# A change to a kernel

A Trainium2 kernel in Tile. Each change is traced through the code before it is run; then its result is given, and at the end why.

## The inputs

From the reference program:

~~~python
D_MODEL = 1024
BATCH = 1
SEQ = 512
DEPTH = 1
CONF_DIM = D_MODEL
CONF_KERNEL = 31
SSM_EXPAND = 2
SSM_INNER = SSM_EXPAND * D_MODEL
SSM_HEAD_DIM = 64
SSM_HEADS = SSM_INNER // SSM_HEAD_DIM
SSM_GROUPS = 4
SSM_STATE = 128
SSM_CONV = 5
SSM_CHUNK = 128
SSM_CONV_CH = SSM_INNER + 2 * SSM_GROUPS * SSM_STATE
IN_SPLITS = (2 * CONF_DIM, SSM_INNER, SSM_INNER, SSM_GROUPS * SSM_STATE,
             SSM_GROUPS * SSM_STATE, SSM_HEADS, SSM_HEADS, D_MODEL, D_MODEL)
IN_COLS = sum(IN_SPLITS)
N_EXPERTS = 32
TOP_K = 4
D_FF = D_MODEL
SWIGLU_ALPHA = 1.702
SWIGLU_LIMIT = 7.0
MOE_BLOCK = 128
EPS = 1e-6
kernel_name = "hybrid_conformer_ssd_moe_encoder"
~~~

The reference program's inputs, by name, type and shape:

~~~text
x: float32 [1, 512, 1024]
c: float32 [1, 1024]
ada_w: float32 [1, 1024, 6144]
ada_b: float32 [1, 6144]
norm_mix_g: float32 [1, 1024]
w_in: float32 [1, 1024, 9280]
conf_dw_w: float32 [1, 31, 1024]
conf_dw_b: float32 [1, 1024]
conf_ln_g: float32 [1, 1024]
conf_ln_b: float32 [1, 1024]
conf_out_w: float32 [1, 1024, 1024]
conf_out_b: float32 [1, 1024]
ssm_conv_w: float32 [1, 5, 3072]
ssm_conv_b: float32 [1, 3072]
dt_bias_f: float32 [1, 32]
dt_bias_b: float32 [1, 32]
a_log_f: float32 [1, 32]
a_log_b: float32 [1, 32]
ssm_d: float32 [1, 32]
ssm_norm_g: float32 [1, 2048]
ssm_out_w: float32 [1, 2048, 1024]
w_o: float32 [1, 1024, 1024]
norm_ffn_g: float32 [1, 1024]
router_w: float32 [1, 1024, 32]
router_b: float32 [1, 32]
w_gu: float32 [1, 32, 1024, 2048]
b_gu: float32 [1, 32, 2048]
w_down: float32 [1, 32, 1024, 1024]
b_down: float32 [1, 32, 1024]
final_ada_w: float32 [1024, 2048]
final_ada_b: float32 [2048]
final_norm_g: float32 [1024]
~~~

## The kernel

This version passes the check below. Parts that the changes do not touch are left out, as marked.

~~~python
import math
from contextlib import ExitStack
import concourse.bass as bass
import concourse.tile as tile
from concourse import mybir
from concourse._compat import with_exitstack
F32 = mybir.dt.float32
F32R = mybir.dt.float32r
BF16 = mybir.dt.bfloat16
I32 = mybir.dt.int32
U32 = mybir.dt.uint32
AF = mybir.ActivationFunctionType
ALU = mybir.AluOpType
PSUM = bass.MemoryType.PSUM
DRAM = bass.MemoryType.DRAM
P = 128
T = 512
NT = T // P
D = 1024
KT = D // P
HEADS = 32
HD = 64
NG = 4
HG = HEADS // NG
CONF_K = 31
SSM_K = 5
NE = 32
TOPK = 4
DFF = 1024
EPS = 1e-6
ALPHA = 1.702
LIMIT = 7.0
C_CONF_A, C_CONF_G, C_Z, C_XS, C_B, C_C, C_DT, C_GC, C_GS = (
    0, 1024, 2048, 4096, 6144, 6656, 7168, 7232, 8256)
@with_exitstack
def encoder_layer_kernel(ctx: ExitStack, tc: tile.TileContext, a, out):
    nc = tc.nc
    V, S, G, PE = nc.vector, nc.scalar, nc.gpsimd, nc.tensor
    const = ctx.enter_context(tc.tile_pool(name="const", bufs=1))
    dram = ctx.enter_context(tc.tile_pool(name="dram", bufs=1, space=DRAM))
    def rows_to_all(ap):
        n = ap.shape[-1]
        return bass.AP(tensor=ap.tensor, offset=ap.offset, ap=[[0, P], [1, n]])
    ones = const.tile([P, P], F32, name="ones")
    V.memset(ones, 1.0)
    ident = const.tile([P, P], F32, name="ident")
    upper = const.tile([P, P], F32, name="upper")
    lower = const.tile([P, P], F32, name="lower")
# ... lines 49 to 53 left out
    mhalf = const.tile([P, NT], F32, name="mhalf")
    V.memset(mhalf, -0.5)
    sel = const.tile([2 * HEADS, HEADS], F32R, name="sel")
    V.tensor_add(sel, ident[:2 * HEADS, :HEADS], ident[:2 * HEADS, HEADS:2 * HEADS])
    selw = const.tile([P, HEADS], F32, name="selw")
# ... lines 59 to 62 left out
    dconst = dense.enter_context(tc.tile_pool(name="dconst", bufs=1))
    onesd = dconst.tile([P, P], F32, name="onesd")
    V.memset(onesd, 1.0 / D)
    ps = dense.enter_context(tc.tile_pool(name="ps", bufs=1, space=PSUM, reuse_waits="tile"))
    wp = dense.enter_context(tc.tile_pool(name="wp", bufs=1, reuse_waits="tile"))
    sb = dense.enter_context(tc.tile_pool(name="sb", bufs=1, reuse_waits="tile"))
    sb1 = dense.enter_context(tc.tile_pool(name="sb1", bufs=1, reuse_waits="tile"))
    sb0 = start.enter_context(tc.tile_pool(name="sb0", bufs=1, reuse_waits="tile", side="right"))
    def bank(tag, name, shape=(P, T)):
        bufs = {"mm": 3, "arg": 1, "cv": 1, "ss": 3}[tag]
        return ps.tile(list(shape), F32, tag=tag, bufs=bufs, name=name)
    NWRAW, NWS = 2, 3
    nsplit = [0]
    def wload(src, dims, name):
        raw = wp.tile([P] + dims, F32, tag="raw", bufs=NWRAW, name=name + "_raw")
        nc.sync.dma_start(raw, src)
        return raw, dims, name
    def wsplit(loaded):
        raw, dims, name = loaded
        hi = wp.tile([P] + dims, F32R, tag="hi", bufs=NWS, name=name + "_hi")
        lo = wp.tile([P] + dims, F32R, tag="lo", bufs=NWS, name=name + "_lo")
        S.copy(hi, raw)
        nsplit[0] += 1
        (G if nsplit[0] % 2 == 0 else V).tensor_sub(lo, raw, hi.bitcast(F32))
        return hi, lo
    w_in = a["w_in"][0].rearrange("(k p) n -> p k n", p=P)
    w_so = a["ssm_out_w"][0].rearrange("(j k p) n -> p j k n", p=P, k=KT)
    w_co = a["conf_out_w"][0].rearrange("(k p) n -> p k n", p=P)
    def group_tiles(g):
        return ([("B", g), ("C", g)] + [("X", 4 * g + j) for j in range(4)] + [("Z", 4 * g + j) for j in range(4)])
    NTAPS, SSD_END, TAP0, NADA, ADA0, ADA1, ADA2, NSSD, SPLIT, SSD0, DTP = (
        5, 4, 0, (3, 1, 2), 5, 18, 50, 1.8, (6, 6, 4), 3, 2)
    conf_tiles = [(t, i) for i in range(KT) for t in ("a", "g")]
    def weave(x, y):
        out_, x, y = [], list(x), list(y)
        while x or y:
            if x:
                out_.append(x.pop(0))
            if y:
                out_.append(y.pop(0))
        return out_
# ... lines 104 to 107 left out
        tiles = group_tiles(g)
# ... lines 109 to 113 left out
    def src_of(t):
        kind, i = t
        if kind == "co":
            return w_co[:, :, i * P:(i + 1) * P], [KT, P]
        if kind in ("so", "sp"):
            return w_so[:, 0 if kind == "so" else 1, :, i * P:(i + 1) * P], [KT, P]
        if kind == "dt":
            return w_in[:, :, C_DT:C_DT + 2 * HEADS], [KT, 2 * HEADS]
        c0 = {"a": C_CONF_A, "g": C_CONF_G, "X": C_XS, "Z": C_Z, "B": C_B, "C": C_C, "gc": C_GC, "gs": C_GS}[kind]
        return w_in[:, :, c0 + i * P:c0 + (i + 1) * P], [KT, P]
    loaded, parts, halves, ypart, hpart = {}, {}, {}, {}, {}
    def do_load(n):
        if n < len(seq) and n not in loaded and n not in parts:
            src, dims = src_of(seq[n])
            loaded[n] = wload(src, dims, f"w{seq[n][0]}{seq[n][1]}")
    def do_split(n):
        if n < len(seq) and n not in parts:
            parts[n] = wsplit(loaded.pop(n))
    cin = sb0.tile([KT, P], F32, name="cin")
    nc.sync.dma_start(cin, a["c"][0].rearrange("(k p) -> k p", p=P))
    xt = sb0.tile([P, NT, D], F32, name="xt")
    ada_w, ada_b = a["ada_w"][0], a["ada_b"][0]
    prm0 = sb0.tile([3 * KT, P], F32, name="prm0")
    nc.scalar.dma_start(prm0[0:KT, :], a["norm_mix_g"][0].rearrange("(k p) -> k p", p=P))
    nc.scalar.dma_start(prm0[KT:, :], ada_b[0:2 * D].rearrange("(k p) -> k p", p=P))
    for tt in range(NT):
        nc.sync.dma_start(xt[:, tt, :], a["x"][0, tt * P:(tt + 1) * P, :])
    araws = {}
    for q in range(2):
        for h in range(2):
            for k in range(KT):
                raw = sb0.tile([P, T], F32, tag="araw", bufs=8, name=f"ada{q}{h}_{k}")
# ... lines 146 to 150 left out
    cact = sb0.tile([KT, P], F32, name="cact")
    S.activation(cact, cin, AF.Tanh, scale=0.5)
    V.scalar_tensor_tensor(cact, cact, 1.0, cin, ALU.add, ALU.mult)
    V.tensor_scalar(cact, cact, 0.5, None, ALU.mult)
# ... lines 155 to 157 left out
    cT = const.tile([P, KT], F32, name="cT")
    V.tensor_copy(cT, pc[:, :KT])
    pm0 = dconst.tile([P, 3 * KT], F32, name="pm0")
    V.tensor_copy(pm0, pc[:, 32:56])
    V.tensor_scalar(pm0[:, 2 * KT:], pm0[:, 2 * KT:], 1.0, None, ALU.add)
    ssq = sb0.tile([P, NT], F32, name="ssq")
    rstd = sb0.tile([P, NT], F32, name="rstd")
    junk = sb0.tile([P, D], F32, name="junk")
    for tt in range(NT):
        S.activation(junk, xt[:, tt, :], AF.Square, accum_out=ssq[:, tt:tt + 1])
    S.activation(rstd, ssq, AF.Copy, bias=EPS, scale=1.0 / D)
    G.tensor_tensor(rstd, rstd, mhalf, ALU.pow)
    for tt in range(NT):
        S.activation(xt[:, tt, :], xt[:, tt, :], AF.Copy, scale=rstd[:, tt:tt + 1])
    xTs = []
    for k in range(KT):
        pt = bank("mm", f"xT{k}")
        for tt in range(NT):
            PE.transpose(pt[:, tt * P:(tt + 1) * P], xt[:, tt, k * P:(k + 1) * P], ident)
        xT = sb0.tile([P, T], F32, name=f"xTs{k}")
# ... lines 178 to 181 left out
    uh = [sb.tile([P, T], F32R, tag="U", bufs=16, name=f"uh{k}") for k in range(KT)]
    ul = [sb.tile([P, T], F32R, tag="U", bufs=16, name=f"ul{k}") for k in range(KT)]
    KH = KT // 2
    def u_half(q):
        accs = [sb0.tile([P, T], F32, tag="acc", bufs=4, name=f"acc{q}{h}") for h in range(2)]
# ... lines 187 to 194 left out
        sh1 = const.tile([P, KH], F32, name=f"sh1{q}")
        sg1 = const.tile([P, KH], F32, name=f"sg1{q}")
# ... lines 197 to 199 left out
        for j in range(KH):
            k = q * KH + j
            xT = xTs[k]
            S.activation(uh[k], xT, AF.Identity, scale=sg1[:, j:j + 1], bias=sh1[:, j:j + 1])
            V.tensor_scalar(xT, xT, sg1[:, j:j + 1], sh1[:, j:j + 1], ALU.mult, ALU.add)
            last = V.tensor_sub(ul[k], xT, uh[k].bitcast(F32))
        return last
    def product_part(n, ks, pt):
        t = seq[n]
        hi, lo = parts[n]
        if t[0] == "dt":
            pt = pt[:2 * HEADS]
        for k in ks:
            rh, rl = (hpart[k] if t[0] == "co" else ypart[k] if t[0] == "so" else ypart[KT + k] if t[0] == "sp"
                      else (uh[k], ul[k]))
            PE.matmul(pt, hi[:, k, :], rh, start=(k == 0 and t[0] != "sp"), stop=False)
            PE.matmul(pt, hi[:, k, :], rl, start=False, stop=False)
            PE.matmul(pt, lo[:, k, :], rh, start=False, stop=(k == KT - 1 and t[0] != "so"))
        return pt
# ... lines 219 to 226 left out
    prm1 = sb0.tile([NP1, D], F32, name="prm1")
# ... lines 228 to 230 left out
    prm2 = sb0.tile([6, 3072], F32, name="prm2")
    nc.gpsimd.dma_start(prm2[0:5, :], a["ssm_conv_w"][0])
    nc.gpsimd.dma_start(prm2[5:6, :], a["ssm_conv_b"][0][None, :])
    prm3 = sb0.tile([16, P], F32, name="prm3")
    nc.gpsimd.dma_start(prm3, a["ssm_norm_g"][0].rearrange("(k p) -> k p", p=P))
    dtb = dconst.tile([P, 2, HEADS], F32, name="dtb")
    alog = dconst.tile([P, 2, HEADS], F32, name="alog")
    drow = dconst.tile([P, HEADS], F32, name="drow")
# ... lines 239 to 243 left out
    c2 = dconst.tile([P, 24, 6], F32, name="c2")
# ... lines 245 to 248 left out
    ssm_ng = dconst.tile([P, 16], F32, name="ssm_ng")
    S.copy(ssm_ng, pp[:, 160:176])
    pp = bank("ss", "pp1")
    c1 = dconst.tile([P, KT, NP1], F32, name="c1")
# ... lines 253 to 259 left out
    sbs = mixer.enter_context(tc.tile_pool(name="sbs", bufs=1, reuse_waits="tile", side="right"))
    shared = {"th", "HC", "m1", "lnsum", "lnmu", "araw", "adacc"}
    HCB, DMB = 8, 3
    def w512(tag, bufs, name, dt_=F32):
        return (sb1 if tag in shared else sbs).tile([P, T], dt_, tag=tag, bufs=bufs, name=name)
    def small(name, tag=None):
        return sbs.tile([P, NT, 2, HEADS], F32, tag=tag or name, bufs=2 if tag else 1, name=name)
    def bc4(t):
        return t[:, None].to_broadcast([P, NT, 2, HEADS])
    aneg = sbs.tile([P, 2, HEADS], F32, name="aneg")
    dt, dta, cdec, eA, wst, ddt = (small(n) for n in ("dt", "dta", "cdec", "eA", "wst", "ddt"))
    rsrc = [sbs.tile([64, T], F32, name=f"rsrc{d}") for d in range(2)]
    rcol = [sbs.tile([P, T], F32R, name=f"rcol{d}") for d in range(2)]
    rrow = [[sbs.tile([P, 4, P], F32R, name=f"rrow{j}{d}") for d in range(2)] for j in range(2)]
# ... lines 274 to 325 left out
    def conv5(ps_in, ct):
        acc = w512("cv5", 2, f"v{ct}")
        S.activation(acc, ps_in, AF.Identity, scale=c2[:, ct, 2:3], bias=c2[:, ct, 5:6])
        for k in (0, 1, 3, 4):
            s = k - SSM_K // 2
            lo_, hi_ = max(0, -s), T - max(0, s)
            V.scalar_tensor_tensor(acc[:, lo_:hi_], ps_in[:, lo_ + s:hi_ + s], c2[:, ct, k:k + 1],
                                   acc[:, lo_:hi_], ALU.mult, ALU.add)
        return acc
    def silu2(dst, half):
        t = w512("th", 2, "th")
        S.activation(t, half, AF.Tanh)
        V.scalar_tensor_tensor(dst, t, 1.0, half, ALU.add, ALU.mult)
    def transposes(src, name):
        pt = bank("mm", name)
        for c in range(NT):
            PE.transpose(pt[:, c * P:(c + 1) * P], src[:, c * P:(c + 1) * P], ident)
        return pt, pt.rearrange("p (c n) -> p c n", c=NT)
    grp, gates, merged, tl = {}, {}, [], {}
    hcs, m1s = {}, {}
    m1_d = dram.tile([KT, P, T], F32, name="m1_d")
    gs_d = dram.tile([KT, P, T], F32, name="gs_d")
    ysT_d = dram.tile([16, P, T], F32, name="ysT_d")
    def group(g):
        if g not in grp:
            grp[g] = dict(
                bT=w512("bT", 2, f"bT{g}"), cT=w512("cT", 2, f"cT{g}"),
                btm=sbs.tile([P, NT, P], F32, tag="btm", bufs=2, name=f"btm{g}"),
                x=sbs.tile([P, NT, T], F32, tag="XZ", bufs=3, name=f"xtm{g}"))
        return grp[g]
    def post(t, pt):
# ... lines 357 to 382 left out
        elif kind == "Z":
# ... lines 384 to 387 left out
            if j == 0:
                g["z"] = sbs.tile([P, NT, T], F32, tag="XZ", bufs=3, name=f"z{i // 4}")
            pt2, v = transposes(zc, f"zt{i}")
            th = w512("th", 2, "th")
            S.activation(th, pt2, AF.Tanh, scale=0.5)
            V.scalar_tensor_tensor(g["z"][:, :, j * P:(j + 1) * P], th.rearrange("p (c n) -> p c n", c=NT), 1.0, v,
                                   ALU.add, ALU.mult)
        elif kind == "a":
# ... lines 396 to 398 left out
        elif kind == "g":
            th = w512("th", 2, "th")
            S.activation(th, pt, AF.Tanh, scale=0.5)
            V.scalar_tensor_tensor(hcs[i], th, 1.0, hcs[i], ALU.add, ALU.mult)
            conv_ready.append(i)
        elif kind == "gc":
            sg = w512("th", 2, f"sgc{i}")
            S.activation(sg, pt, AF.Tanh, scale=0.5)
            nc.sync.dma_start(m1_d[i], sg)
        elif kind == "gs":
            sg = w512("th", 2, f"sgs{i}")
            S.activation(sg, pt, AF.Tanh, scale=0.5)
            nc.sync.dma_start(gs_d[i], sg)
        elif kind == "sp":
# ... lines 413 to 415 left out
        elif kind == "co":
# ... lines 417 to 421 left out
            h_, l_ = (tl["mg"].tile([P, T], F32R, tag="Y", bufs=16, name=f"m{j}{i}") for j in "hl")
# ... lines 423 to 426 left out
    def head8(t, c, d, h0):
        return t[:, c, d, h0:h0 + HG, None].to_broadcast([P, HG, HD])
    def v8(t):
        return t.rearrange("p (h e) -> p h e", h=HG)
    def ssd(g):
# ... lines 432 to 434 left out
        H = {}
        todo = [(0, 0), (1, 3), (0, 1), (1, 2), (0, 2), (1, 1)]
        prev = {0: None, 1: None}
        def weighted(d, c):
            xw = w512("xw", 2, f"xw{g}{d}{c}")
            G.tensor_mul(v8(xw), v8(xtm[:, c, :]), head8(wst, c, d, h0))
            return xw
# ... lines 442 to 462 left out
        def args(c, half):
            cs = slice(c * P, (c + 1) * P)
            ex = w512("ex", 2, f"ex{g}{c}{half}")
            for d in (0, 1):
                pg = bank("arg", f"arg{g}{c}{half}{d}")
                rr = rrow[half][d]
                for i in range(4):
                    hh = h0 + 4 * half + i
                    S.activation(rr[0:64, i, :], rsrc[d][:, cs], AF.Copy, scale=selw[0:64, hh:hh + 1])
                PE.matmul(pg, rcol[d][:, cs], rr.rearrange("p h i -> p (h i)"), start=True, stop=True)
                if d == 0:
# ... lines 474 to 477 left out
            dm = sbs.tile([P, 4, P], F32, tag="dm", bufs=DMB, name=f"dm{g}{c}{half}")
            for i in range(4):
                hh = h0 + 4 * half + i
                S.activation(dm[:, i, :], upper, AF.Identity, scale=ddt[:, c, 0, hh:hh + 1],
                             bias=dt[:, c, 1, hh:hh + 1])
            dmf = dm.rearrange("p h i -> p (h i)")
            G.tensor_mul(dmf, dmf, ex)
            return dm
        def begin(c):
            cs = slice(c * P, (c + 1) * P)
            pcb = bank("ss", f"cb{g}{c}")
            PE.matmul(pcb[:, :P], bT[:, cs], cTt[:, cs], start=True, stop=True)
            cb = sbs.tile([P, P], F32, tag="cb", bufs=2, name=f"cb{g}{c}")
            S.copy(cb, pcb[:, :P])
            cbd = sbs.tile([P, 1], F32, tag="cbd", bufs=2, name=f"cbd{g}{c}")
            cbj = sbs.tile([P, P], F32, tag="cbj", bufs=1, name=f"cbj{g}{c}")
            V.scalar_tensor_tensor(cbj, cb, 1.0, ident, ALU.mult, ALU.mult, accum_out=cbd)
            deff = sbs.tile([P, HG], F32, tag="deff", bufs=2, name=f"deff{g}{c}")
            V.scalar_tensor_tensor(deff, dt[:, c, 1, h0:h0 + HG], cbd, drow[:, h0:h0 + HG], ALU.mult, ALU.add)
            return cb, deff
        def carried(c, deff):
            acc = w512("yacc", 2, f"yacc{g}{c}")
            G.tensor_mul(v8(acc), v8(xtm[:, c, :]), deff[:, :, None].to_broadcast([P, HG, HD]))
            cs = slice(c * P, (c + 1) * P)
            for d in (0, 1):
                if (d, c) in H:
                    po = bank("ss", f"po{g}{c}{d}")
                    PE.matmul(po, cTt[:, cs], H[d, c], start=True, stop=True)
                    t1 = w512("t1", 2, f"t1{g}{c}{d}")
                    V.tensor_mul(v8(t1), v8(po), head8(eA, c, d, h0))
                    G.tensor_add(acc, acc, t1)
            return acc
        def masked(dm, cb):
            G.tensor_mul(dm, dm, cb[:, None, :].to_broadcast([P, 4, P]))
        def product(c, half, dm, py):
            for i in range(4):
                h = 4 * half + i
                PE.matmul(py[:, h * HD:(h + 1) * HD], dm[:, i, :], xtm[:, c, h * HD:(h + 1) * HD],
                          start=True, stop=True)
        def gated(c, acc, py):
            z = q["z"]
            V.tensor_add(acc, acc, py)
            V.tensor_mul(acc, acc, z[:, c, :])
            sq = sbs.tile([P, 1], F32, tag="sq", bufs=2, name=f"sq{g}{c}")
            yj = w512("t1", 2, f"yj{g}{c}")
            S.activation(yj, acc, AF.Square, accum_out=sq)
            S.activation(sq, sq, AF.Copy, bias=4 * EPS, scale=1.0 / T)
            G.tensor_tensor(sq, sq, mhalf[:, 0:1], ALU.pow)
            S.activation(acc, acc, AF.Copy, scale=sq)
        def out_(c, acc):
            cs = slice(c * P, (c + 1) * P)
            pt = bank("ss", f"yT{g}{c}")
            for j in range(4):
                PE.transpose(pt[:, j * P:(j + 1) * P], acc[:, j * P:(j + 1) * P], ident)
            yT = w512("yT", 1, f"yT{g}{c}")
            S.copy(yT, pt)
            nc.sync.dma_start(ysT_d[4 * g:4 * g + 4, :, cs].rearrange("k p t -> p k t"),
                              yT.rearrange("p (k t) -> p k t", k=4))
# ... lines 536 to 556 left out
    def conv31():
        m = CONF_K // 2
        for i in range(KT):
# ... lines 560 to 563 left out
            acc = hcs[i]
            S.activation(acc, h, AF.Identity, scale=c1[:, i, m:m + 1], bias=c1[:, i, 31:32])
            for k in range(CONF_K):
                s = k - m
# ... lines 568 to 574 left out
    def conf_norm():
# ... lines 576 to 602 left out
        for tt in range(NT):
            PE.matmul(pv[:, tt:tt + 1], sq_[:, tt * P:(tt + 1) * P], onesd[:, 0:1], start=True, stop=True)
        rs4 = sb1.tile([P, NT], F32, name="lnrs4")
        S.activation(rs4, pv[:, :NT], AF.Copy, bias=EPS)
        G.tensor_tensor(rs4, rs4, mhalf, ALU.pow)
        yield False
        pb = bank("ss", "lnrs")
        for tt in range(NT):
# ... lines 611 to 617 left out
        for i in range(KT):
            t = hcs[i]
            V.tensor_mul(t, t, rs)
            S.activation(t, t, AF.Identity, scale=c1[:, i, 32:33], bias=c1[:, i, 33:34])
            silu2(t, t)
            x1_, x2_ = (tl["hp"].tile([P, T], F32R, name=f"ht{j}{i}") for j in "hl")
# ... lines 624 to 627 left out
    ada_d = dram.tile([48, P], F32, name="ada_d")
    adac = sb1.tile([P, 48], F32, name="adac")
# ... lines 630 to 632 left out
        def columns(i, h, acc):
            pt = bank("ss", f"ada{i}{h}")
            for j in range(4):
                PE.matmul(pt[:, j:j + 1], acc[:, j * P:(j + 1) * P], ones[:, 0:1], start=True, stop=True)
            V.tensor_copy(adac[:, 8 * i + 4 * h:8 * i + 4 * h + 4], pt[:, 0:4])
# ... lines 638 to 674 left out
    def y_parts(k):
        yr = w512("araw", 3, f"yr{k}")
        nc.sync.dma_start(yr, ysT_d[k])
        if k < KT:
            h_, l_ = (tl["mg"].tile([P, T], F32R, tag="Y", bufs=16, name=f"y{j}{k}") for j in "hl")
        else:
            h_, l_ = (sb.tile([P, T], F32R, tag="U", bufs=16, name=f"y{j}{k}") for j in "hl")
        S.activation(h_, yr, AF.Copy, scale=ssm_ng[:, k:k + 1])
        V.scalar_tensor_tensor(l_, yr, ssm_ng[:, k:k + 1], h_.bitcast(F32), ALU.mult, ALU.subtract)
        ypart[k] = (h_, l_)
    def product_of(n):
        t = seq[n]
        if n in early:
            return product_part(n, range(KH, KT), early.pop(n))
        if t[0] == "sp":
            pt = halves.pop(t[1])
        else:
            pt = bank("mm", f"p{t[0]}{t[1]}")
        if t[0] == "so":
            halves[t[1]] = pt
        return product_part(n, range(KT), pt)
    def open_tail():
        tl["g2"] = tl["keep"].tile([P, D], F32, name="row_g2")
        tl["sc"] = sc = tl_stack.enter_context(tc.tile_pool(name="tlc", bufs=1, reuse_waits="tile", side="right"))
        for nm in ("g1", "gv", "sh2"):
            tl[nm] = sc.tile([P, D], F32, name="row_" + nm)
        for nm, i in (("g1", 0), ("sh2", 1), ("gv", 2), ("g2", 3)):
            nc.sync.dma_start(tl[nm], rows_to_all(ada_d[8 * i:8 * i + 8, :].rearrange("a b -> (a b)")))
        g_ = sc.tile([P, D], F32, tag="vtm", bufs=2, name="g_")
        nc.sync.dma_start(g_, rows_to_all(a["norm_ffn_g"][0]))
        V.scalar_tensor_tensor(tl["gv"], tl["gv"], 1.0, g_, ALU.add, ALU.mult)
        V.tensor_scalar(tl["g1"], tl["g1"], 0.5, None, ALU.mult)
    def open_router():
        sc = tl["sc"]
        rw = sc.tile([P, KT, NE], F32, name="rw")
        nc.sync.dma_start(rw, a["router_w"][0].rearrange("(k p) e -> p k e", p=P))
        rb = sc.tile([P, NE], F32, name="rb")
        nc.sync.dma_start(rb, rows_to_all(a["router_b"][0]))
        rr_ = sc.tile([3 * KT, P], F32, tag="rr", bufs=1, name="rrows")
# ... lines 714 to 717 left out
        rc = sc.tile([P, 3, KT], F32, name="rc")
# ... lines 719 to 728 left out
    WOE = 2
    def load_wo():
        k = len(wo_load)
        raw = wr.tile([P, D], F32, tag="wraw", bufs=3, name=f"wraw{k}")
        wo_load.append((nc.sync.dma_start(raw, a["w_o"][0, k * P:(k + 1) * P, :]), raw))
    def split_wo():
        k = len(wo)
        raw = wo_load[k][1]
        hi = (wr if k < WOE else wl).tile([P, D], F32R, name=f"woh{k}")
        lo = (wr if k < WOE else wl).tile([P, D], F32R, name=f"wol{k}")
        S.copy(hi, raw)
        V.tensor_sub(lo, raw, hi.bitcast(F32))
        wo.append((hi, lo))
# ... lines 742 to 746 left out
    slot = 0
    n = 0
    credit = [0.0, 0.0, 0.0]
    def background(ntaps, nssd, nada=2):
        nonlocal conv_live
        for p_ in list(posts):
            if next(p_, "end") == "end":
                posts.remove(p_)
        for j, rate in enumerate((nssd, nada, ntaps)):
            credit[j] += rate
        if not ssds:
            credit[0] = 0.0
        while credit[0] >= 1.0 and ssds:
            credit[0] -= 1.0
            if next(ssds[0], "end") == "end":
                ssds.pop(0)
        while credit[1] >= 1.0:
            credit[1] -= 1.0
            if next(ada, "end") in ("end", False):
                credit[1] = 0.0
        while credit[2] >= 1.0 and conv_live:
            credit[2] -= 1.0
            r = next(conv, "end")
            if r == "end":
                conv_live = False
            if r is not True:
                credit[2] = 0.0
    def ada_rate(n):
        if "keep" in tl:
            return NADA[2] if "taps" in tl else 0
        return NADA[0] if ADA0 < n < ADA1 else NADA[1] if n > ADA2 else 0
    while n < len(seq):
        t = seq[n]
        if t == ("gs", SSD_END):
            while ssds:
                background(NTAPS if n >= TAP0 else 0, 3)
            while posts:
                background(NTAPS if n >= TAP0 else 0, 2)
            mixer.close()
            tl["keep"] = ctx.enter_context(tc.tile_pool(name="keep", bufs=1, reuse_waits="tile", side="right"))
            tl["mg"] = tl_mg.enter_context(tc.tile_pool(name="mg", bufs=1, reuse_waits="tile", side="right"))
            wr = tl_mg.enter_context(tc.tile_pool(name="wr", bufs=1, reuse_waits="tile", side="right"))
            tl["hp"] = tl_hp.enter_context(tc.tile_pool(name="hp", bufs=1, reuse_waits="tile", side="right"))
# ... lines 790 to 799 left out
        if t[0] == "co":
            gates[t[1]] = (w512("m1", 2, f"rm{t[1]}"), w512("th", 2, f"rg{t[1]}"))
            nc.sync.dma_start(gates[t[1]][0], m1_d[t[1]])
            nc.sync.dma_start(gates[t[1]][1], gs_d[t[1]])
        if t[0] == "sp":
            gates[t[1]] = w512("th", 2, f"rg{t[1]}")
            nc.sync.dma_start(gates[t[1]], gs_d[t[1]])
        do_load(n + 3)
# ... lines 808 to 828 left out
    NRAW, NEARLY, NHL, HK = 7, 6, 4, 2
    NS, ND, NSMALL, NOVR = 2, 2, 16, 24
    NB, HB, FIXED = NE + ND, P // 2, 100
    NLARGE = NE - NS - NSMALL
# ... lines 833 to 835 left out
    ovr = keep.tile([1, 2 * NOVR + 2], I32, name="ovr")
    osel = keep.tile([2 * NE, NOVR], F32R, name="osel")
    selb = keep.tile([2 * NE, NB], F32R, name="selb")
    expb = keep.tile([1, NB], I32, name="expb")
    w_0 = keep.tile([P, NS], F32, name="w_0")
    toks_0 = keep.tile([P, NS], I32, name="toks_0")
    w_b = keep.tile([P, NB], F32, name="w_b")
    toks_b = keep.tile([P, NB], I32, name="toks_b")
    iota_e = keep.tile([P, NE], F32, name="iota_e")
    moe = ExitStack()
    mw = moe.enter_context(tc.tile_pool(name="mw", bufs=1, reuse_waits="tile"))
    scp = moe.enter_context(tc.tile_pool(name="scp", bufs=1, reuse_waits="tile"))
    tlps, tlw = ExitStack(), ExitStack()
    ps = tlps.enter_context(tc.tile_pool(name="tlps", bufs=1, space=PSUM, reuse_waits="tile"))
    wl = tlw.enter_context(tc.tile_pool(name="wl", bufs=1, reuse_waits="tile"))
    def ob(name):
        return ps.tile([P, T], F32, tag="o", bufs=3, name=name)
    def wa_(name):
        return ps.tile([P, T], F32, tag="wa", bufs=4, name=name)
    def wo_product(tt, n, ks, pt):
        ts_, cs = slice(tt * P, (tt + 1) * P), slice(n * T, (n + 1) * T)
        for k in ks:
            l, r = [m[:, ts_] for m in merged[k]], wo[k]
            PE.matmul(pt, l[0], r[0][:, cs], start=(k == 0), stop=False)
            PE.matmul(pt, l[1], r[0][:, cs], start=False, stop=False)
            PE.matmul(pt, l[0], r[1][:, cs], start=False, stop=(k == KT - 1))
    def load_x(tt):
        x1.append(x1p.tile([P, D], F32, tag="x1", bufs=X1B, name=f"x1_{tt}"))
        nc.sync.dma_start(x1[tt], a["x"][0, tt * P:(tt + 1) * P, :])
    X1B = 2
    x1 = []
    was = [[wa_(f"wa{tt}{n}") for n in range(2)] for tt in range(2)]
    tl_hp.close()
# ... lines 869 to 873 left out
    x1p = tl_stack.enter_context(tc.tile_pool(name="x1p", bufs=1, reuse_waits="tile", side="right"))
    su = scp.tile([P, P], BF16, name="su")
    sub_ = scp.tile([P, P], F32, name="sub_")
    V.tensor_sub(sub_, upper, ident)
    V.tensor_copy(su, sub_)
    ones_b = scp.tile([P, P], BF16, name="ones_b")
    V.memset(ones_b, 1.0)
    G.iota(iota_e, pattern=[[1, NE]], base=0, channel_multiplier=0, allow_small_or_imprecise_dtypes=True)
    zero_c = scp.tile([P, 1], F32, name="zero_c")
    V.memset(zero_c, 0.0)
    iota_r = scp.tile([P, P], F32, name="iota_r")
    G.iota(iota_r, pattern=[[1, P]], base=0, channel_multiplier=0, allow_small_or_imprecise_dtypes=True)
    rpos = scp.tile([P, NB], F32, name="rpos")
    def put(places_, first):
        places_ = list(places_)
        step = places_[1] - places_[0] if len(places_) > 1 else 1
        G.iota(rpos[:, places_[0]:places_[-1] + 1:step], pattern=[[1, len(places_)]], base=first, channel_multiplier=0,
               allow_small_or_imprecise_dtypes=True)
# ... lines 892 to 900 left out
    NONE = 2 * T
    tok = scp.tile([P, NT], I32, name="tok")
    G.iota(tok, pattern=[[P, NT]], base=0, channel_multiplier=1)
    tokm = scp.tile([P, NT], F32, name="tokm")
    V.tensor_copy(tokm, tok)
    V.tensor_scalar(tokm, tokm, float(-NONE), None, ALU.add)
    tab_d = dram.tile([(T + HB) * NE, 2], I32, name="tab_d")
    v_d = dram.tile([T, D], F32, name="v_d")
    y_d = dram.tile([T, D], F32, name="y_d")
    for k in range(KT):
        if len(wo_load) < KT:
            load_wo()
        if len(wo) < KT:
            split_wo()
        for tt in range(2):
            for n in range(2):
                wo_product(tt, n, [k], was[tt][n])
        if k in (3, 5, 7):
            load_x(len(x1))
    open_router()
    ohb, ents, dests = [], [], []
    pslot = ps.tile([P, T], F32, tag="slot", bufs=1, name="pslot")
    zero_b = scp.tile([P, P], BF16, name="zero_b")
# ... lines 924 to 926 left out
    def chain(tt):
        ts_ = slice(tt * P, (tt + 1) * P)
        def st(name, n, dt_=F32, bufs=2):
            return (scp if bufs == NT else sc).tile([P] + (n if isinstance(n, list) else [n]), dt_, tag=name, bufs=bufs,
                                                    name=f"{name}{tt}")
        vT = st("vT", [KT, P], bufs=1)
        v = sc.tile([P, D], F32, tag="vtm", bufs=2, name=f"v{tt}")
        sq, sq2 = st("vsq", 1), st("vsq2", 2)
        def half(n, pt):
            cs = slice(n * T, (n + 1) * T)
            V.tensor_mul(pt, pt, tl["g1"][:, cs])
            V.tensor_add(x1[tt][:, cs], x1[tt][:, cs], pt)
            pt = ob(f"vT{tt}{n}")
            for k in range(4):
                PE.transpose(pt[:, k * P:(k + 1) * P], x1[tt][:, (4 * n + k) * P:(4 * n + k + 1) * P], ident)
            cp = S.copy(vT[:, 4 * n:4 * n + 4, :], pt.rearrange("p (k t) -> p k t", k=4))
            with tc.issue_after(cp.ins):
                S.activation(v[:, cs], x1[tt][:, cs], AF.Square, accum_out=sq2[:, n:n + 1])
        if tt < 2:
            yield
# ... lines 947 to 954 left out
            yield
            half(1, pts[1])
        pl = ob(f"lg{tt}")
        for k in range(KT):
            PE.matmul(pl[:, :NE], vT[:, k, :], tl["rw"][:, k, :], start=(k == 0), stop=(k == KT - 1))
        V.tensor_add(sq, sq2[:, 0:1], sq2[:, 1:2])
        S.activation(sq, sq, AF.Copy, bias=EPS, scale=1.0 / D)
        G.tensor_tensor(sq, sq, mhalf[:, 0:1], ALU.pow)
        nc.sync.dma_start(y_d[ts_, :], x1[tt])
        c0, c1_ = slice(0, T), slice(T, D)
        S.activation(v[:, c0], x1[tt][:, c0], AF.Copy, scale=sq)
        G.tensor_mul(v[:, c0], v[:, c0], tl["gv"][:, c0])
        G.tensor_add(v[:, c0], v[:, c0], tl["sh2"][:, c0])
        V.scalar_tensor_tensor(v[:, c1_], x1[tt][:, c1_], sq, tl["gv"][:, c1_], ALU.mult, ALU.mult)
        V.tensor_add(v[:, c1_], v[:, c1_], tl["sh2"][:, c1_])
        vs.append(v)
        if tt < NT - 1:
            nc.sync.dma_start(v_d[ts_, :], v)
        yield
        lg, mx, ix, ixf = st("lg", NE), st("mx", 8), st("ix", 8, U32), st("ixf", TOPK)
        V.scalar_tensor_tensor(lg, pl[:, :NE], sq, tl["rb"], ALU.mult, ALU.add)
        V.max(out=mx, in_=lg)
        V.max_index(out=ix, in_max=mx, in_values=lg)
# ... lines 978 to 1003 left out
        V.tensor_reduce(out=rk, in_=oh, axis=mybir.AxisListType.X, op=ALU.add)
# ... lines 1005 to 1028 left out
    def go_on(tt, n):
        for _ in range(n):
            next(chains[tt])
# ... lines 1032 to 1044 left out
    def places():
        H = 2 * NE
        pplace = ps.tile([P, 2, T], F32, tag="dn", bufs=1, name="pplace")
        def pbk(name):
            return pplace[:, 1, :]
        work = ms.tile([P, D], F32, tag="hh", bufs=2, name="pwork")
        used = [360]
        def t1(name, n=1, rows_=H):
            used[0] += n
            return work[:rows_, used[0] - n:used[0]]
# ... lines 1055 to 1075 left out
        V.tensor_reduce(out=rank, in_=gt[:, NS:], axis=mybir.AxisListType.X, op=ALU.add)
# ... lines 1077 to 1086 left out
        for s_ in slots:
            pst = pbk("pst")
            PE.transpose(pst[:H, 0:P], s_, ident)
            t_ = ms.tile([H, P], F32, tag="hl", bufs=2, name=f"slotsT{len(sT)}")
# ... lines 1091 to 1101 left out
        su64 = ms.tile([H, 2, NE], F32, tag="hh", bufs=2, name="su64")
# ... lines 1103 to 1112 left out
        V.tensor_reduce(out=nb, in_=fl, axis=mybir.AxisListType.X, op=ALU.add)
# ... lines 1114 to 1141 left out
    def scatter_table():
        fill = ms.tile([P, (T + HB) * NE // P, 2], I32, tag="hy", bufs=3, name="fill")
# ... lines 1144 to 1147 left out
        for tt in range(NT):
# ... lines 1149 to 1155 left out
    ovr_d = dram.tile([2, NOVR], I32, name="ovr_d")
# ... lines 1157 to 1159 left out
    def rows(b):
        return slice(0, HB if b in small else P)
    def expert(s):
        if s not in regs:
            regs[s] = nc.sync.value_load(expb[0:1, s:s + 1], min_val=0, max_val=NE - 1)
        return regs[s]
    def weights_of(s):
        if s < NS:
            return a["w_gu"][0, s], a["w_down"][0, s]
        e_ = expert(s)
        return (a["w_gu"][0][bass.ds(e_, 1)].rearrange("o p n -> (o p) n"),
                a["w_down"][0][bass.ds(e_, 1)].rearrange("o p n -> (o p) n"))
# ... lines 1172 to 1180 left out
    def m_load(n, dma=nc.sync):
# ... lines 1182 to 1186 left out
        raw = (mw if j < NEARLY else mw2).tile([P, 2 * DFF], F32, tag=f"raw{j}", bufs=1, name=f"mr{n}")
# ... lines 1188 to 1204 left out
    with tc.issue_after(wo_load[-1][0].ins):
        for n in range(NEARLY):
            m_load(n)
    ms = mw2 = None
    slot = {}
    def m_split(n):
        if n >= len(chunks):
            return
        raw = raws.pop(n)
        hi = mh.tile([P, 2 * DFF], F32R, tag="hi", bufs=NHL, name=f"mh{n}")
        lo = mh.tile([P, 2 * DFF], F32R, tag="lo", bufs=NHL, name=f"ml{n}")
        S.copy(hi, raw)
        V.tensor_sub(lo, raw, hi.bitcast(F32))
        hls[n] = (hi, lo)
    order = [b for st_ in steps for b in st_]
    def gather_block(b, w_, tok_, sel_):
        if b in order:
            x_ = xg[order.index(b) % 2]
        else:
            x_ = ms.tile([P, D], F32, tag="sg", bufs=1, name="xo")
            V.memset(x_, 0.0)
        r = rows(b)
        x_ = x_[r]
        gathered.append(nc.gpsimd.indirect_dma_start(
            out=x_, out_offset=None, in_=v_d, in_offset=bass.IndirectOffsetOnAxis(ap=tok_[r], axis=0),
            bounds_check=T - 1, oob_is_err=False))
        slot[b] = dict(w=w_[r], tok=tok_[r], sel=sel_, x=x_)
    def gather(s):
        if s >= NE:
            return
        for b in steps[s]:
            if b < NS:
                gather_block(b, w_0[:, b:b + 1], toks_0[:, b:b + 1], sel[:, b:b + 1])
            else:
                gather_block(b, w_b[:, b:b + 1], toks_b[:, b:b + 1], selb[:, b:b + 1])
    def two_parts(src, name, b, scale=None):
        n = HB if b in small else P
        pt = ps.tile([P, KT, P], F32, tag="tr", bufs=1, name="tr" + name)[:, :, :n]
        for k in range(KT):
            PE.transpose(pt[:, k, :], src[:, k * P:(k + 1) * P], ident[:n, :n])
        both = ms.tile([P, KT, P], F32R, tag=name + "h", bufs=2, name=name + "h")
        if b in small:
            hi, lo = both[:, :, :n], both[:, :, n:]
        else:
            hi, lo = both, ms.tile([P, KT, P], F32R, tag=name + "l", bufs=2, name=name + "l")
        if scale is None:
            S.copy(hi, pt)
            V.tensor_sub(lo, pt, hi.bitcast(F32))
        else:
            S.activation(hi, pt, AF.Copy, scale=scale)
            V.scalar_tensor_tensor(lo, pt, scale, hi.bitcast(F32), ALU.mult, ALU.subtract)
        return both if b in small else hi, lo
    def x_parts(s):
        if s < NE:
            for b in steps[s]:
                if b in small:
                    slot[b]["fold"] = f_ = folds[small_at.index(b) % 2 if b < NE else 2]
                    G.tensor_copy(f_[:HB, :HB], selb[:, b:b + 1].bitcast(F32).to_broadcast([H2, HB]))
                slot[b]["xT"] = two_parts(slot[b]["x"], "x", b)
    SILU_LIMIT = ALPHA * LIMIT / (1.0 + math.exp(-ALPHA * LIMIT))
    def act(b, gate, up, c0, n):
        q, r = slot[b], rows(b)
        if "h" not in q:
            q["h"] = ms.tile([P, DFF], F32, tag="hy", bufs=3, name=f"h{b}")[r]
        sg = ms.tile([P, DFF], F32, tag="sg", bufs=1, name=f"sg{b}")[r, c0:c0 + n]
        h = q["h"][:, c0:c0 + n]
        S.activation(sg, gate[r], AF.Silu, scale=ALPHA)
        V.tensor_scalar(h, up[r], LIMIT + 1.0, 1.0 - LIMIT, ALU.min, ALU.max)
        V.scalar_tensor_tensor(h, sg, SILU_LIMIT, h, ALU.min, ALU.mult)
    def h_parts(blocks):
        for b in blocks:
            slot[b]["hT"] = two_parts(slot[b].pop("h"), "h", b, 1.0 / ALPHA)
    def leave(b, cols, pd):
        q, r = slot[b], rows(b)
        if "y" not in q:
            q["y"] = ms.tile([P, D], F32, tag="hy", bufs=3, name=f"y{b}")[r]
        V.scalar_tensor_tensor(q["y"][:, cols], pd[r], q["w"], tl["g2"][r, cols], ALU.mult, ALU.mult)
    def scatter(b):
        q = slot.pop(b)
        nc.gpsimd.indirect_dma_start(out=y_d, out_offset=bass.IndirectOffsetOnAxis(ap=q["tok"], axis=0),
                                     in_=q["y"], in_offset=None, bounds_check=T - 1, oob_is_err=False,
                                     compute_op=ALU.add)
    def bias(pt, b, tab, cols):
        PE.matmul(pt, slot[b]["sel"].to_broadcast([2 * NE, P]), tab[:2 * NE, cols], start=False, stop=True)
    def three3(pt, l, r, k, w, cols, first):
        PE.matmul(pt, l[:, k, :], w[0][:, cols], start=first, stop=False)
        PE.matmul(pt, r[:, k, :], w[0][:, cols], start=False, stop=False)
        PE.matmul(pt, l[:, k, :], w[1][:, cols], start=False, stop=False)
    def two2(pt, l, k, w, cols, first):
        PE.matmul(pt, l[:, k, :], w[0][:, cols], start=first, stop=False)
        PE.matmul(pt, l[:, k, :], w[1][:, cols], start=False, stop=(k == KT - 1))
    def lower(pt, tab):
        S.copy(tab[HB:], pt[HB:])
    def folded(pt, b, tab):
        PE.matmul(pt, slot[b]["fold"], tab, start=False, stop=True, skip_group_check=True)
    def banks(tag, b):
        return ps.tile([P, 2, T], F32, tag=tag, bufs=1, name=f"{tag}_{b}")
    def flat(pt):
        return pt.rearrange("p j n -> p (j n)")
    def parts(b, src, k, pt, w, cols, first):
        if b in small:
            two2(pt, slot[b][src][0], k, w, cols, first)
        else:
            three3(pt, *slot[b][src], k, w, cols, first)
    pend, late = {}, []
    def act_small(b, gate, up, cols):
        for (pt, c0, n), at in zip(((gate, 0, D), (up, D, D)) if cols is None else
                                   ((gate, cols.start, T), (up, D + cols.start, T)), range(2)):
            for j in range(n // T):
                folded(pt[:, j * T:(j + 1) * T], b, bgu[:, c0 + j * T:c0 + (j + 1) * T])
        act(b, gate, up, 0 if cols is None else cols.start, D if cols is None else T)
    def out_small(b, pt, cols, last):
        for c0 in range(cols.start, cols.stop, T):
            folded(pt[:, c0 - cols.start:c0 - cols.start + T], b, bdn[:, c0:c0 + T])
            leave(b, slice(c0, c0 + T), pt[:, c0 - cols.start:c0 - cols.start + T])
        if last:
            scatter(b)
    def m_product(n, kind, blocks, k):
# ... lines 1323 to 1340 left out
        elif kind == "gu":
# ... lines 1342 to 1349 left out
            if kp == 3:
                cols = slice(n_ * T, (n_ + 1) * T)
                (g1_, u1_), (g2_, u2_) = ([x[:, h, :] for h in range(2)] for x in pend["gu"])
                for h, pt in enumerate((g1_, u1_)):
                    bias(pt, b, bgu, slice(h * D + n_ * T, h * D + (n_ + 1) * T))
                act(b, g1_, u1_, n_ * T, T)
                for h, pt in enumerate((g2_, u2_)):
                    lower(pt, bgu[:, h * D + n_ * T:h * D + (n_ + 1) * T])
                late.append(lambda: act_small(blocks[1], g2_, u2_, cols))
        elif len(blocks) == 1:
            if k == 0:
# ... lines 1361 to 1392 left out
    mw2 = moe.enter_context(tc.tile_pool(name="mw2", bufs=1, reuse_waits="tile"))
    xgp = moe.enter_context(tc.tile_pool(name="xgp", bufs=1, reuse_waits="tile"))
    xg = [xgp.tile([P, D], F32, name=f"xg{j}") for j in range(2)]
# ... lines 1396 to 1405 left out
    mh = moe.enter_context(tc.tile_pool(name="mh", bufs=1, reuse_waits="tile"))
    ms = moe.enter_context(tc.tile_pool(name="ms", bufs=1, reuse_waits="tile"))
    slots12 = ms.tile([P, 4 * NE], F32, name="slots12")
    S.copy(slots12, pslot[:, 0:4 * NE])
    slots = [slots12[:, 0:2 * NE], slots12[:, 2 * NE:]]
    tlps.close()
    ps = moe.enter_context(tc.tile_pool(name="mps", bufs=1, space=PSUM, reuse_waits="tile"))
# ... lines 1413 to 1420 left out
    bgu = ms.tile([P, 2 * DFF], F32R, name="bgu")
    bdn = ms.tile([P, D], F32R, name="bdn")
    folds = [ms.tile([P, P], F32R, name=f"fold{j}") for j in range(3)]
# ... lines 1424 to 1427 left out
    for b_, src, more in ((bgu[:H2, 0:D], a["b_gu"][0][:, 0:D], 0.0), (bgu[:H2, D:], a["b_gu"][0][:, D:], 1.0),
                          (bdn[:H2], a["b_down"][0], 0.0)):
        raw = ms.tile([H2, D], F32, tag="hy", bufs=3, name="braw")
# ... lines 1431 to 1433 left out
    def bias_table(b_, raw, more):
        if more:
            V.tensor_scalar(raw, raw, more, None, ALU.add)
        S.copy(b_, raw)
        V.tensor_sub(b_[NE:], raw[NE:], b_[NE:].bitcast(F32))
    def final_rows():
        for x_, nm, i in zip(xg, ("shf", "gf"), (4, 5)):
            tl[nm] = x_
            nc.sync.dma_start(x_, rows_to_all(ada_d[8 * i:8 * i + 8, :].rearrange("a b -> (a b)")))
        tl["g_"] = ms.tile([P, D], F32, tag="hy", bufs=3, name="gfin")
        nc.sync.dma_start(tl["g_"], rows_to_all(a["final_norm_g"]))
    for n, (kind, s, k) in enumerate(chunks):
        if n:
            m_load(n + NRAW - 1)
        if n == len(chunks) - 4:
            with tc.issue_after(last_load[0].ins):
                final_rows()
        m_split(n + NHL - 1)
# ... lines 1452 to 1472 left out
    with tc.For_i(0, n_rest, 1) as b:
        er = ms.tile([1, 2], I32, tag="er", bufs=1, name="er")
# ... lines 1475 to 1477 left out
        os_ = ms.tile([2 * NE, 1], F32R, tag="os", bufs=1, name="os_")
        V.tensor_copy(os_, osel[:, bass.ds(b, 1)])
        t_ = ms.tile([P, 2], I32, tag="otab", bufs=1, name="otab")
# ... lines 1481 to 1492 left out
        for n in range(base, len(chunks)):
            if n > base:
                m_load(n + NRAW - 1)
            m_split(n + NHL - 1)
            m_product(n, chunks[n][0], [NB], chunks[n][2])
            if n == base + KT - 1:
                h_parts([NB])
    fin = []
    for tt in range(NT):
        f12 = mw.tile([P, 2, D], F32, tag=f"raw{tt}", bufs=1, name=f"fin{tt}")
        f1, f2 = f12[:, 0, :], f12[:, 1, :]
        nc.sync.dma_start(f1, y_d[tt * P:(tt + 1) * P, :])
        sq = ms.tile([P, 1], F32, name=f"fsq{tt}")
        S.activation(f2, f1, AF.Square, accum_out=sq)
        S.activation(sq, sq, AF.Copy, bias=EPS, scale=1.0 / D)
        G.tensor_tensor(sq, sq, mhalf[:, 0:1], ALU.pow)
        V.scalar_tensor_tensor(f2, f1, sq, tl["gf"], ALU.mult, ALU.mult)
        fin.append(f2)
    for tt in range(NT):
        for n in range(2):
            cs = slice(n * T, (n + 1) * T)
            (G if tt == 0 else V).tensor_add(fin[tt][:, cs], fin[tt][:, cs], tl["shf"][:, cs])
        nc.sync.dma_start(out[0, tt * P:(tt + 1) * P, :], fin[tt])
    moe.close()
_INS = ['x', 'c', 'ada_w', 'ada_b', 'norm_mix_g', 'w_in', 'conf_dw_w', 'conf_dw_b', 'conf_ln_g', 'conf_ln_b', 'conf_out_w', 'conf_out_b', 'ssm_conv_w', 'ssm_conv_b', 'dt_bias_f', 'dt_bias_b', 'a_log_f', 'a_log_b', 'ssm_d', 'ssm_norm_g', 'ssm_out_w', 'w_o', 'norm_ffn_g', 'router_w', 'router_b', 'w_gu', 'b_gu', 'w_down', 'b_down', 'final_ada_w', 'final_ada_b', 'final_norm_g']
_OUTS = [((1, 512, 1024), 'float32')]
def kernel(**inputs):
# ... lines 1520 to 1526 left out
    for name in _INS:
# ... lines 1528 to 1531 left out
        args.append(nc.dram_tensor(f"in_{name}_dram", a.shape, _mybir.dt.from_np(a.dtype), kind="ExternalInput").ap())
    for i, (shape, dtype) in enumerate(_OUTS):
        dt = _mybir.dt.from_np(_np.dtype(dtype))
        args.append(nc.dram_tensor(f"out_{i}_dram", shape, dt, kind="ExternalOutput").ap())
# ... lines 1536 to 1541 left out
~~~

## The check

Each version is built for the chip and then run in the instruction-level simulator with its race detector on. The run must end, and the outputs must be finite and agree with the reference within bounds. A version can fail by a data race, a semaphore race, a deadlock, NaN or inf, wrong values, a read of memory that it has not written, or a refusal by the build. The simulator fills memory that was never written with NaN and refuses most reads of bytes that still belong to an earlier tile. Tile gives a tile its slot at its first write; tiles of one tag take their slots in the order in which the code first writes them, while other ready work may be reordered; a deadlock over slots is found when the kernel is built.

## Change 1, to the kernel above

~~~diff
--- before.py
+++ after.py
@@ -92,6 +92,7 @@
         return ([("B", g), ("C", g)] + [("X", 4 * g + j) for j in range(4)] + [("Z", 4 * g + j) for j in range(4)])
     NTAPS, SSD_END, TAP0, NADA, ADA0, ADA1, ADA2, NSSD, SPLIT, SSD0, DTP = (
         5, 4, 0, (3, 1, 2), 5, 18, 50, 1.8, (6, 6, 4), 3, 2)
+    ZERO_Y = 24
     conf_tiles = [(t, i) for i in range(KT) for t in ("a", "g")]
     def weave(x, y):
         out_, x, y = [], list(x), list(y)
@@ -344,6 +345,8 @@
     grp, gates, merged, tl = {}, {}, [], {}
     hcs, m1s = {}, {}
     m1_d = dram.tile([KT, P, T], F32, name="m1_d")
+    x1_d = dram.tile([T, D], F32, name="x1_d")
+    y_d = dram.tile([T, D], F32, name="y_d")
     gs_d = dram.tile([KT, P, T], F32, name="gs_d")
     ysT_d = dram.tile([16, P, T], F32, name="ysT_d")
     def group(g):
@@ -777,6 +780,12 @@
         return NADA[0] if ADA0 < n < ADA1 else NADA[1] if n > ADA2 else 0
     while n < len(seq):
         t = seq[n]
+        if n == ZERO_Y:
+            zy = w512("th", 2, "zy")
+            V.memset(zy, 0.0)
+            for tt in range(NT):
+                for h in range(2):
+                    nc.sync.dma_start(y_d[tt * P:(tt + 1) * P, h * T:(h + 1) * T], zy)
         if t == ("gs", SSD_END):
             while ssds:
                 background(NTAPS if n >= TAP0 else 0, 3)
@@ -906,7 +915,6 @@
     V.tensor_scalar(tokm, tokm, float(-NONE), None, ALU.add)
     tab_d = dram.tile([(T + HB) * NE, 2], I32, name="tab_d")
     v_d = dram.tile([T, D], F32, name="v_d")
-    y_d = dram.tile([T, D], F32, name="y_d")
     for k in range(KT):
         if len(wo_load) < KT:
             load_wo()
@@ -960,7 +968,7 @@
         V.tensor_add(sq, sq2[:, 0:1], sq2[:, 1:2])
         S.activation(sq, sq, AF.Copy, bias=EPS, scale=1.0 / D)
         G.tensor_tensor(sq, sq, mhalf[:, 0:1], ALU.pow)
-        nc.sync.dma_start(y_d[ts_, :], x1[tt])
+        nc.sync.dma_start(x1_d[ts_, :], x1[tt])
         c0, c1_ = slice(0, T), slice(T, D)
         S.activation(v[:, c0], x1[tt][:, c0], AF.Copy, scale=sq)
         G.tensor_mul(v[:, c0], v[:, c0], tl["gv"][:, c0])
@@ -1278,7 +1286,7 @@
         q, r = slot[b], rows(b)
         if "y" not in q:
             q["y"] = ms.tile([P, D], F32, tag="hy", bufs=3, name=f"y{b}")[r]
-        V.scalar_tensor_tensor(q["y"][:, cols], pd[r], q["w"], tl["g2"][r, cols], ALU.mult, ALU.mult)
+        S.activation(q["y"][:, cols], pd[r], AF.Copy, scale=q["w"])
     def scatter(b):
         q = slot.pop(b)
         nc.gpsimd.indirect_dma_start(out=y_d, out_offset=bass.IndirectOffsetOnAxis(ap=q["tok"], axis=0),
@@ -1498,10 +1506,15 @@
             if n == base + KT - 1:
                 h_parts([NB])
     fin = []
+    for j in range(2):
+        tl["x1", j] = (mw2 if j else mw).tile([P, 2, D], F32, tag=f"raw{6 * j}", bufs=1, name=f"x1f{j}")
+        nc.sync.dma_start(tl["x1", j], x1_d[2 * j * P:2 * (j + 1) * P, :].rearrange("(t p) n -> p t n", p=P))
     for tt in range(NT):
-        f12 = mw.tile([P, 2, D], F32, tag=f"raw{tt}", bufs=1, name=f"fin{tt}")
+        f12 = mw.tile([P, 2, D], F32, tag=f"raw{tt + 1}", bufs=1, name=f"fin{tt}")
         f1, f2 = f12[:, 0, :], f12[:, 1, :]
         nc.sync.dma_start(f1, y_d[tt * P:(tt + 1) * P, :])
+        V.tensor_mul(f1, f1, tl["g2"])
+        V.tensor_add(f1, f1, tl["x1", tt // 2][:, tt % 2, :])
         sq = ms.tile([P, 1], F32, name=f"fsq{tt}")
         S.activation(f2, f1, AF.Square, accum_out=sq)
         S.activation(sq, sq, AF.Copy, bias=EPS, scale=1.0 / D)
~~~

### Trace

1. Hunks, in order.
 - A constant `ZERO_Y = 24`.
 - DRAM tiles `x1_d` and `y_d`, both `[512, 1024]` F32, are made beside `m1_d`.
 - In the `seq` loop, at `n == ZERO_Y`, a tile of tag `th` (pool `sb1`, 2 bufs) is zeroed by Vector and sent by 8 sync DMAs to `y_d`.
 - The later `y_d` creation is removed.
 - `chain` stores `x1[tt]` to `x1_d` instead of `y_d`.
 - `leave` uses a ScalarE Copy with scale `q["w"]` instead of the Vector op with `tl["g2"]`.
 - The final part loads `x1_d` into tags `raw0` (`mw`) and `raw6` (`mw2`), moves `fin` to `raw1..raw4`, and adds a multiply by `tl["g2"]` and an add of x1.

2. Names. Is `y_d` bound before each use? The new line stands at function level beside `m1_d`, and the first use is in the `while` loop further down. `chain` and `scatter` are closures of the same function. The removed line was the only other printed binding, so all uses meet one tile. `x1_d` is bound at the same place and does not clash with `x1` or `x1p`. Both are in pool `dram`, with distinct names.

3. The zero fill. Which bytes are written? For tt=0, h=0: rows 0..127, columns 0..511. For tt=0, h=1: columns 512..1023. For tt=1 and tt=2: rows 128..383. For tt=3, h=1: rows 384..511, columns 512..1023. That is 8 × 128 × 512 = 524288 elements, equal to 512 × 1024. The source is `[P, T]` and every destination slice is `[128, 512]`. The full tensor becomes 0.0.

4. Does the branch run exactly once? `n` starts at 0 and `seq` holds 16 conf tiles, 40 group tiles, a dt tile and the gate and output tiles, so 24 is inside it. The increment is in the left-out lines 808 to 828. The printed uses (`do_load(n + 3)`, `seq[n]`, `n in early`) treat n as an index of single tiles. A repeat would only write zeros again before the experts. No printed line skips an index.

5. Tag `th`. Does `zy` have a slot, and can it lock? `shared` contains `"th"`, so `w512` takes it from `sb1`, with shape, dtype and bufs equal to the other `th` tiles. The memset follows the tile call at once, so the first write stands in code order. Printed holders of `th` (`silu2`, `post` kinds Z, g, gc, gs) write at once and are read by an operation right after or by a DMA. `zy` is released after its 8 DMAs, which wait on the memset. A later `th` tile that gets its slot waits for those DMAs, and they wait for nothing later in the code. The `rg` tiles, which are held longer, come only with kinds `co` and `sp`, much later. `post` and `ssd` are partly left out, but no printed wait returns to `zy`. No cycle, and no space growth.

6. Are the zero writes ordered before the accumulates? `scatter` on the GpSimd queue writes `out=y_d` with `compute_op=ALU.add`, which reads and later writes its destination. The Trainium skill's page "DMA: Bandwidth & Descriptors" warns that another write landing between is lost unless the earlier DMA's semaphore is awaited. Both accesses name the same tracked tile `y_d`, so the tile framework records the write-after-write and puts in the wait. The scatters among themselves name the whole `y_d` as they did, and their ordering does not hang on the removed x1 store.

7. Does anything lose a wait through the removed x1 store? The x1 store to `y_d` had to precede the scatters; now nothing adds x1 there. `x1_d` is written four times, `ts_` = 0..127 up to 384..511, columns 0..1023, each from `x1[tt]` after both halves: `half(1, pts[1])` stands above it, and for tt < 2 the halves belong to the same generator. Reuse of the `x1` slot (2 bufs) waits for that DMA as a reader of `x1[tt]`, the same kind of reader as before. Closed by `nc.sync.dma_start(x1_d[ts_, :], x1[tt])`.

8. `leave` on ScalarE. Legal operands? The input `pd[r]` is in PSUM, which ScalarE may read; the output is F32 in SBUF. The scale `q["w"]` is `w_[r]`, an F32 `[rows, 1]` operand, and r is 0..63 or 0..127, matching rows of `pd[r]` and `q["y"]`. Copy with a per-partition scale appears in `y_parts`. Widths: in `out_small`, T columns of `pt` against `slice(c0, c0 + T)`. The callers in `m_product` are left out, but the former op had `tl["g2"][r, cols]` as a 2-D operand of the same extent, so `pd[r]` and `cols` agree.

9. Does the engine move expose a PSUM race or a slot cycle? ScalarE now reads a bank that TensorE wrote in `folded`. The pair is in tracked PSUM tiles, and same-bank accesses of different engines are serialized. Tag `hy` (3 bufs) has `h` first written by Vector and `y` now by ScalarE. `y` needs the slot of an earlier `hy` tile; an `h` is released by transposes, a `y` by the scatter. The transposes need ScalarE work from `two_parts`, which precedes in code for those earlier tiles. Each wait points to earlier code, so no cycle follows from the printed lines.

10. The arithmetic. Formerly row = x1 + Σ (pd·w)·g2. Now `y_d` = Σ pd·w, then `V.tensor_mul(f1, f1, tl["g2"])` and the add of x1. g2 depends only on the column since `rows_to_all` gives every partition the same row, so factoring it out is exact up to rounding. Rows with out-of-range tokens are still dropped by `bounds_check=T - 1, oob_is_err=False`. A token with no scatter would keep 0 and yield x1.

11. Is `tl["g2"]` alive at the end? It was allocated from `tl["keep"]`, entered on `ctx`, as an own tile without a shared tag. `final_rows` rebinds only `shf`, `gf` and `g_` onto `xg` and `hy`. The expert loop used it as late as the former `leave`. Shape `[P, D]` equals f1's.

12. Final tiles. j=0: `mw`, tag `raw0`; j=1: `mw2`, tag `raw6`. `m_load` puts j < 6 in `mw` and j = 6 in `mw2`, so both tags exist in those pools. `[P, 2, D]` is 8192 bytes, as is `[P, 2 * DFF]`. `fin` takes `raw1`..`raw4`, all in `mw`, disjoint from `raw0`. No slot is asked for twice, and no bytes are added. Does an unconsumed weight load remain in one? The slot's release waits for its accessors, all earlier in code. `mw2` was reset to None but is rebound by `mw2 = moe.enter_context(...)`, and `moe.close()` comes last.

13. Indices of x1. `"(t p) n -> p t n"` on rows 0..255 gives t=0: rows p, t=1: rows 128+p. tt=0 reads `[x1,0][:,0]`; tt=1 `[:,1]`; tt=3 reads `("x1",1)` t=1, rows 256+128+p = 384+p. Matches the `y_d` slice. The partition dimension leads on the SBUF side, with no later partition step. Reads of `x1_d` and `y_d` follow their tracked writers, the loop's scatters included.

14. Neighbours. The two new Vector operations have SBUF inputs that both start at partition 0. `S.activation(f2, f1, AF.Square...)` reads f1 after the add through tracked dependencies, and the last normalisation uses the new f1.

15. Forecast: no fault was found. The riskiest new access is the accumulating scatter onto the early-zeroed `y_d`, closed by the eight full-cover `dma_start(y_d[...], zy)` on the same tracked tile. What remains uncertain is the hidden increment of `n` and hidden holders of tag `th`. The version is expected to pass.

Verdict before the run: it passes the check (chance of passing: 87 in 100).

### Result

The version passed the check.

## Why change 1 passed

A near version deadlocked:

~~~text
DeadlockException: Deadlock detected!
Tile mr384_16104 (needed by I-16063, BassTileLoopBlock from kernel.py::1484) is waiting for a slot of tag 'raw6' of pool 'mw2' (bufs=1); all of that tag's slots are held by x1f1_15920.
If the tiles on a line above must be live at the same time, raise bufs= for their tag or give some of them another tag.
  line 1549, in kernel: with _tile.TileContext(nc) as tc:
~~~

From that version to this one:

~~~diff
--- before.py
+++ after.py
@@ -1449,7 +1449,4 @@
             tl[nm] = x_
             nc.sync.dma_start(x_, rows_to_all(ada_d[8 * i:8 * i + 8, :].rearrange("a b -> (a b)")))
-        for j in range(2):
-            tl["x1", j] = (mw2 if j else mw).tile([P, 2, D], F32, tag=f"raw{6 * j}", bufs=1, name=f"x1f{j}")
-            nc.sync.dma_start(tl["x1", j], x1_d[2 * j * P:2 * (j + 1) * P, :].rearrange("(t p) n -> p t n", p=P))
         tl["g_"] = ms.tile([P, D], F32, tag="hy", bufs=3, name="gfin")
         nc.sync.dma_start(tl["g_"], rows_to_all(a["final_norm_g"]))
@@ -1510,4 +1507,7 @@
                 h_parts([NB])
     fin = []
+    for j in range(2):
+        tl["x1", j] = (mw2 if j else mw).tile([P, 2, D], F32, tag=f"raw{6 * j}", bufs=1, name=f"x1f{j}")
+        nc.sync.dma_start(tl["x1", j], x1_d[2 * j * P:2 * (j + 1) * P, :].rearrange("(t p) n -> p t n", p=P))
     for tt in range(NT):
         f12 = mw.tile([P, 2, D], F32, tag=f"raw{tt + 1}", bufs=1, name=f"fin{tt}")
~~~

The place most likely to break is the pair of x1 tiles that borrow the weight slots `raw0` and `raw6`, each with `bufs=1`. The block `with tc.For_i(0, n_rest, 1) as b:` still needs those slots: its body calls `m_load(n + NRAW - 1)`, which allocates `tag=f"raw{j}"`.

The passing version makes the x1 tiles after `fin = []`, behind the loop. The loop's weight tiles then come first and are released by accessors that lie earlier.

The near version made them inside `final_rows`, called at `n == len(chunks) - 4`, before the loop. Their only printed reader, `V.tensor_add(f1, f1, tl["x1", tt // 2][:, tt % 2, :])`, stands after it. `x1f1` therefore held `raw6` until code that follows the loop, while the loop needed `raw6` for `mr384`. The message names this pair: `mr384_16104`, needed by a `BassTileLoopBlock`, waits for `raw6` of `mw2`, "held by x1f1_15920". 384 = 54·7 + 6 fits `NRAW` 7.

The deciding rule comes from the message and the stated slot rule: a `bufs=1` slot is not given out again until its holder's last reader has finished. The build stopped there, so no program reached a chip. A matching cycle on `raw0` is likely but not reported.

The trace in hindsight. Step 12 decided it: it put the x1 tiles in `raw0` and `raw6`, kept `fin` in `raw1`..`raw4`, and found the slot's earlier accessors "all earlier in code". It did not name the overflow loop as the later user that an earlier placement would block, so the margin was closed in general terms only.

The pass settles, in the simulator, the open doubts of step 15: the hidden increment of `n` and hidden holders of `th`. It also settles the slot orders of steps 5 and 9. Steps 4, 5 and 8 rested partly on left-out lines, as did step 7 for the halves when tt < 2. Nothing here is shown on a chip.

To carry over. When a change borrows a `bufs=1` tag for a tile read only after a loop, by code that depends on the loop, check whether the loop's body still allocates that tag; if it does, the borrowing tile should be first written after the loop, unless `bufs=` is raised or it gets another tag.
